# A change to a kernel

A Trainium2 kernel in raw Bass. Each change is traced through the code before it is run; then its result is given, and at the end why.

## The inputs

From the reference program:

~~~python
D_MODEL = 1024
BATCH = 1
SEQ = 256
DEPTH = 2
MLA_HEADS = 8
MLA_NOPE = 64
MLA_ROPE = 32
MLA_V = 64
MLA_QK = MLA_NOPE + MLA_ROPE
MLA_Q_RANK = 256
MLA_KV_RANK = 128
ROPE_THETA = 10000.0
Q_BLOCK = 128
MOBA_HEADS = 8
MOBA_HEAD_DIM = 64
MOBA_W = MOBA_HEADS * MOBA_HEAD_DIM
MOBA_BLOCK = 256
MOBA_TOPK = 3
MOBA_Q_CHUNK = 16
S5_GROUP = 16
S5_GROUPS = D_MODEL // S5_GROUP
S5_STATE = 64
S5_CHUNK = 128
DT_MIN = 1e-3
DT_MAX = 1e-1
D_FF = 4 * D_MODEL
EPS = 1e-6
N_EVEN = (DEPTH + 1) // 2
N_ODD = DEPTH // 2
IN_SIZES = [MLA_Q_RANK, MLA_KV_RANK, MLA_ROPE, MOBA_W, MOBA_W, MOBA_W]
IN_COLS = sum(IN_SIZES)
IN_SPLITS = [int(v) for v in np.cumsum(IN_SIZES)[:-1]]
MIX_WIDTH = MLA_HEADS * MLA_V + MOBA_W
DEPTH_2 = 1
D_MIX = D_MODEL
CONV_CH = D_MIX // 2
CONV_GROUPS = 8
CONV_K = 3
N_HEADS = 8
N_KV_HEADS = 2
HEAD_DIM = 64
ATTN_WIDTH = N_HEADS * HEAD_DIM
KV_WIDTH = N_KV_HEADS * HEAD_DIM
IN_WIDTH = 3 * CONV_CH + ATTN_WIDTH + 2 * KV_WIDTH
WINDOW = 128
BLOCK = 128
def setup_inputs(seed=0):
    out = dict(first_inputs(seed))
    for name, value in second_inputs(seed + 1).items():
        if name != "x":
            out[name + "_2"] = value
    return out
def setup_inputs(seed=0):
    import zlib
    import numpy as np
    out = dict(_drawn_inputs(seed))
    spreads = {}
    factors = {'mix_norm_g': 5.642,
     'g_cq': 8.0,
     'g_ckv': 8.0,
     'g_qn_mla': 8.0,
     'g_kn_mla': 8.0,
     'g_qn_moba': 8.0,
     'g_kn_moba': 8.0,
     'lam_re': 64.0,
     'lam_im': 30.368,
     'log_dt': 34.544,
     'b_re': 40.392,
     'b_im': 41.152,
     'c_re': 42.0,
     'c_im': 40.736,
     'b_ada_2': 3.953,
     'norm1_g_2': 2.674,
     'q_norm_g_2': 8.0,
     'k_norm_g_2': 8.0,
     'sinks_2': 200.0,
     'rel_bias_2': 11.591,
     'conv_out_g_2': 102.439,
     'attn_out_g_2': 100.492,
     'norm2_g_2': 30.16,
     'ffn_norm_g': 4.872,
     'peer_wq_2': 3.788,
     'peer_keys_2': 3.868,
     'peer_u_2': 4.853,
     'peer_v_2': 3.876}
    for name, (base, spread) in spreads.items():
        noise = np.random.default_rng([zlib.crc32(name.encode()), seed]).standard_normal(out[name].shape)
        drawn = base * np.exp(spread * noise) if base else spread * noise
        out[name] = jnp.asarray(drawn.astype(out[name].dtype))
    for name, factor in factors.items():
        out[name] = (out[name] * factor).astype(out[name].dtype)
    return out
~~~

## The kernel

This version passes the check below. Parts that the changes do not touch are left out, as marked.

~~~python
import math
from contextlib import ExitStack
import concourse.bass as bass
from concourse import mybir
import numpy as np
ALU = mybir.AluOpType
ACT = mybir.ActivationFunctionType
AX = mybir.AxisListType
F32 = mybir.dt.float32
F32R = mybir.dt.float32r
U32 = mybir.dt.uint32
I32 = mybir.dt.int32
NEG = -1.0e30
EPS = 1e-6
UNIT = 1024
NRAW = 4
NDEEP = 8
CUT = 512
# ... lines 19 to 25 stand in the diff
OFF_GB = OFF_XR + 2048
OFF_HN = OFF_GB + 2048
OFF_SM = OFF_HN + 2048
def small_layout():
    cols = [("ident", 128), ("mixg", 16), ("lre", 32), ("lim", 32), ("ldt", 32), ("cmask", 128), ("iota", 128), ("bones", 128), ("ones", 1), ("eps", 1),
            ("cos", 32), ("sin", 32), ("iota16", 16), ("starts", 16), ("i32", 32),
# ... lines 32 to 35 left out
    at, out = 0, {}
# ... lines 37 to 40 left out
SML, SMN = small_layout()
# ... lines 42 to 47 left out
    at, out = 0, []
    for first, last, width in ((0, 1, 16), (1, 4, 8), (4, 8, 4), (8, 16, 1)):
# ... lines 50 to 56 left out
        self.sem, self.n, self.at = sem, 0, {}
# ... lines 58 to 66 left out
class Bank(Signal):
    def take(self, e, *use):
        if self.n:
            e.wait_ge(self.sem, self.n)
        self(*use)
# ... lines 72 to 80 left out
    for _ in main:
# ... lines 82 to 92 left out
    for _ in steps:
# ... lines 94 to 97 left out
def build_in(ctx, nc, T, out):
# ... lines 99 to 114 left out
    parts_in = sem("parts_in")
# ... lines 116 to 121 left out
    mm_done = signal("matmul_done")
    u_done = signal("up_units_done")
    bank = [signal(f"bank{i}_empty", Bank) for i in range(8)]
# ... lines 125 to 128 left out
    copied = signal("copied")
# ... lines 130 to 151 left out
    pick_v = signal("pick_vector")
# ... lines 153 to 159 left out
    def V(off, *dims, p0=0, p1=128):
        n = 1
        for d in dims:
            n *= d
        ap = ar[p0:p1, off:off + n]
        if len(dims) == 2:
            ap = ap.rearrange("p (a b) -> p a b", a=dims[0])
        elif len(dims) == 3:
            ap = ap.rearrange("p (a b c) -> p a b c", a=dims[0], b=dims[1])
        return ap
    def sm(name, p1=128):
        o, n = SML[name]
        return ar[0:p1, OFF_SM + o:OFF_SM + o + n]
    def B(ap, shape):
        return ap.to_broadcast(list(shape))
    def pb(i, *dims):
        n = 1
        for d in dims:
            n *= d
        ap = ps[i][:, 0:n]
        if len(dims) == 2:
            ap = ap.rearrange("p (a b) -> p a b", a=dims[0])
        elif len(dims) == 3:
            ap = ap.rearrange("p (a b c) -> p a b c", a=dims[0], b=dims[1])
        return ap
    places = {}
    def stat(name, n):
        if name not in places:
            places[name] = sum(m for _, m in places.values()), n
            assert sum(m for _, m in places.values()) <= NST - 32
        o = OFF_ST + places[name][0]
        return ar[:, o:o + n]
# ... lines 192 to 195 left out
    for layer in range(2):
        plan += [(f"ff1_{layer}", T["w_ff1"][layer, u], UNIT, 2) for u in range(32)]
        plan += [(f"ff2_{layer}", T["w_ff2"][layer, u], UNIT, 2) for u in range(32)]
        if layer == 0:
            plan += [("w_glu", T["w_glu"][u], UNIT, 2) for u in range(16)]
    plan += [("w_qkv", T["w_qkv0"][u], UNIT, 2) for u in range(4)]
    plan += [("w_qkv", T["w_qkv1"][u], 512, 2) for u in range(4)]
    plan += [("w_conv", T["w_conv"][u], UNIT, 2) for u in range(12)]
    plan += [("w_out", T["w_out"][u], UNIT, 2) for u in (0, 2, 3, 4, 6, 1, 7, 5)]
    plan += [("peer_wq", T["peer_wq"][u], UNIT, 2) for u in range(16)]
    plan += [("peer_u", T["peer_u"][u], UNIT, 0) for u in range(128)]
    plan += [("peer_v", T["peer_v"][u], UNIT, 2) for u in range(128)]
    chunks = [(i, c) for i, x in enumerate(plan) for c in range(x[3])]
    end = {}
    for n, (i, _) in enumerate(chunks):
        end[plan[i][0]] = n + 1
    last_cut = {i: n for n, (i, _) in enumerate(chunks)}
    len_of = {name: sum(plan[i][0] == name for i, _ in chunks) for name in end}
    first_u = next(i for i, x in enumerate(plan) if x[0] == "peer_u")
    first_v = next(i for i, x in enumerate(plan) if x[0] == "peer_v")
    DEEP = (23552, OFF_GB + 1024, OFF_HN, OFF_HN + 1024)
    def raw_place(i):
        m = i - first_v
        turn, k = divmod(m, NDEEP)
        if m < 0:
            return OFF_RING + (i % NRAW) * UNIT, ring_in[i % NRAW], i // NRAW + 1, i - NRAW
        if k < NDEEP - NRAW:
            return DEEP[k], deep_in[k], turn + 1, i - NDEEP if turn else None
# ... lines 224 to 230 left out
        _, landed, count, _ = raw_place(i)
# ... lines 232 to 237 left out
        i, _ = chunks[n]
# ... lines 239 to 242 left out
    ident = sm("ident")
# ... lines 244 to 281 left out
    def unit(K, hs, t, qt, kt, d, v, o, bias=None, sink=None, kv_head=None):
        ks = hs if kv_head is None else (kv_head, kv_head)
        return dict(K=K, q=[qt[0:d, h, t * 128:(t + 1) * 128] for h in hs], k=[kt[0:d, h, 0:K] for h in ks],
                    v=v, o=o, bias=bias, sink=sink, less_sink=less_sinks[:, hs[0]:hs[0] + 2])
# ... lines 286 to 316 left out
    def groups(gens):
        first, last = {0: 24, 4: 23, 6: 28, 2: 33}, {4: 29, 0: 28, 6: 32, 2: 37}
# ... lines 319 to 356 left out
    ADA_PARTS = (2, 5, 0, 1, 3, 4)
# ... lines 358 to 362 left out
    def ada_column(n):
        part, k = ADA_PARTS[n // 8], n % 8
# ... lines 365 to 382 left out
    i32, d_rows, g_rows = V(SK, 32), V(SK + 32, 32), V(SK + 64, 32)
# ... lines 384 to 394 left out
    ident4 = sm("ident").rearrange("p (c j) -> p j c", j=4)
# ... lines 396 to 401 left out
    def s5_bent(b):
        return V(OFF_HN + 512 * b, 8, 64)
    def s5_turns(b):
        n = OFF_GB - SROT
        o = SROT - 20480 + 512 * b
        return V(20480, 2, n)[:, :, o:o + 512]
    X = V(0, 128, ND)
# ... lines 409 to 429 stand in the diff
        return 1 + 250 * (n - N_LATE) // (N_PASS - N_LATE)
    qp = V(QP, 16, 256)
    scs = V(SCO, 2, 16, 128)
    keys = V(18432, 16, 128)
    def score_bank(t, b):
        return 2 + (2 * b + 1 - t) % 4
    SEL, SEL2 = 13312, 10240
# ... lines 437 to 441 left out
    PW, PJ = V(SEL2, 128), V(SEL2 + 128, 128)
    PM, PJf = V(SEL2 + 256, 128), V(SEL2 + 384, 128)
    STEP, PX, PY = V(OFF_HN + 1024, 8, 16), V(OFF_HN + 1152, 128), V(OFF_HN + 1280, 128)
    RIA = [V(SEL2 + 512 + 128 * m, 128) for m in range(3)]
    SUM = V(SEL2 + 896, 8)
    TMP = [V(OFF_HN + 256 * m, 256) for m in range(2)]
    PICK_ROWS, PICK_EXP, PICK_END = 12, {1: 18, 0: 53}, {1: 23, 0: 54}
    iaT, ibT, gT = V(OFF_GB, 256), V(OFF_GB + 256, 256), V(OFF_GB + 512, 256)
    nib, ng = V(OFF_GB + 768, 64, 2), V(OFF_GB + 896, 64, 2)
    iota = sm("iota")
    ONES_AT = (OFF_HN, OFF_HN + 1024, 23552)
    def one_hots(s):
        o = ONES_AT[s % len(ONES_AT)]
        return V(o, 4, 128), V(o + 512, 4, 128)
    def one_hot_by(s, k):
        if k == 0:
            return "vector"
        return "pool" if k == 1 or k == 2 and s % 2 else "scalar"
    def spread_steps():
        n_left, s, emptied, known, late, due, queue = 4 * (64 - N_EARLY // 2), 0, 0, N_EARLY // 2, None, [], []
        n_spread = ND // 4
        i, row = 0, N_BETWEEN
# ... lines 464 to 498 left out
    def sync_program(e):
        e.dma_start(V(OFF_SM, SM_FIRST), T["small"][:, 0:SM_FIRST]).then_inc(small_in, 16)
        e.wait_ge(x_in[0], 16)
        for i, (_, source, _, _) in enumerate(plan):
# ... lines 503 to 513 left out
            if i == 2:
                e.dma_start(V(OFF_SM + SM_FIRST, SMN - SM_FIRST), T["small"][:, SM_FIRST:SMN]).then_inc(rest_in, 16)
            elif i == 5:
                e.dma_start(V(RANK, 2, 768), T["w_uq"].rearrange("k p n -> p k n")).then_inc(rank_in, 16)
                e.dma_start(V(RANK + 1536, 1024), T["w_ukv"]).then_inc(rank_in, 16)
    def tensor_program(e):
        at = dict(n=0)
        def mm(o, l, r, start, stop):
            return e.matmul(o, l, r, start=start, stop=stop)
        def three(o, l, r, start, stop):
# ... lines 524 to 666 left out
        def heads_T(src, nh, d, rows, *key):
            for b in range((nh + 3) // 4):
                bk = head_bank(*key, b)
                if b == 0:
                    e.wait_ge(*scaled["heads", rows])
# ... lines 672 to 693 left out
        def attention(name, att, ready):
            def scores(u):
# ... lines 696 to 701 left out
                if c["bias"] is None:
                    if u == 0:
                        e.wait_ge(*copied["mask"])
# ... lines 705 to 956 left out
        def group_rms(c, at_row):
# ... lines 958 to 974 left out
            for n in range(4):
                for g in range(2):
                    ins = mm(pb(bk, 4, 128)[64 * g:64 * g + 64, n, :], B(wide[:, n, g:g + 1], [128, 64]), ident, True, True)
            ins.then_inc(*mm_done("group_wide", c))
            yield
        def scores(b):
# ... lines 981 to 983 left out
            for t in (1, 0):
                bk = score_bank(t, b)
                bank[bk].take(e, "key_scores", t, b)
                for m in range(4):
                    ins = mm(pb(bk, 4, 128)[:, m, :], qp[:, 4 * b + m, t * 128:(t + 1) * 128], keys[:, 4 * b + m, :],
                             True, True)
                ins.then_inc(*mm_done("key_scores", t, b))
        def pick():
            for t in (1, 0):
                for n in range(PICK_END[t]):
                    if t == 1 and n == PICK_ROWS:
                        rows_of_h()
                    yield
                e.wait_ge(*pick_v["gates", t])
                bank[6].take(e, "picked", t)
                for m in range(3):
                    ins = e.transpose(pb(6, 4, 128)[:, m, :], RIA[m], ident)
                ins.then_inc(*turned("picked", t))
                if t == 1:
# ... lines 1003 to 1008 stand in the diff
            w = raw(first_u + u).rearrange("p (k n) -> p k n", k=8)
            e.wait_ge(*raw_in(first_u + u))
            src = hT5
            if u == 0:
                e.wait_ge(*bank[7]["norm", 5])
            elif u == U_COPY:
                e.wait_ge(*copied["u input"])
            if u >= U_COPY:
                src = hU
            if m == 0:
                bank[j % 2].take(e, "u", j)
            for k in range(8):
                ins = mm(pb(j % 2, 2, ND)[:, m, :], w[:, k, :], src[:, k, 0:ND], k == 0, k == 7)
# ... lines 1022 to 1025 left out
        def rows_of_h():
            e.wait_ge(*bank[7]["norm", 5])
            for n in range(4):
                bk, first, half = row_bank[n], 192 + 32 * (n // 2), n % 2
                bank[bk].take(e, "rows", n)
                for k in range(4):
                    for sg in range(4):
                        ins = mm(pb(bk, 4, 128)[32 * sg:32 * sg + 32, k, :], hT5[:, 4 * half + k, first:first + 32],
# ... lines 1034 to 1051 stand in the diff
        def down_T(name):
            for j in range(63):
                hi, both_parts = HQ[j % 4][0], HQB[:, j % 4]
                for m in range(2):
                    first = j == 0 and m == 0
                    if (j, m) in ROW_SUMS:
                        row_sums(*ROW_SUMS[j, m])
                    for hf in range(2):
# ... lines 1060 to 1062 left out
                        for b in ((0, 2, 3, 1) if first else range(4)):
                            k, cols = 4 * hf + b, slice(128 * b, 128 * b + 128)
                            if first:
                                bank[k].take(e, name)
                            mm(pb(k, 2, ND), h[:, cols], both_parts[:, m, :, 0:ND], first, False)
                            ins = mm(pb(k, 2, ND)[:, 0, :], l[:, cols], hi[:, m, 0:ND], False, False)
                        ins.then_inc(*w_used())
            down_T_last(name)
        def down_T_last(name):
# ... lines 1072 to 1078 left out
            for hf in range(2):
                for b in range(4):
                    k, cols = 4 * hf + b, slice(128 * b, 128 * b + 128)
                    for m in range(2):
                        h, l = piece(2 * m + hf)
# ... lines 1084 to 1090 stand in the diff
                for t in range(2):
                    bk = 4 * hf + t
                    for k in range(4 * hf, 4 * hf + 4):
                        e.wait_ge(*bank[k]["peer_v"])
                    bank[bk].take(e, "out", t, hf)
                    for kk in range(4):
                        ins = e.transpose(ps[bk][:, 128 * kk:128 * kk + 128],
                                          row_out[:, 4 * hf + kk, 128 * t:128 * t + 128], ident)
# ... lines 1099 to 1101 left out
        for _ in range(9):
            mm(pb(2, 4, 128)[:, 0, :], zeros, zeros, True, True)
# ... lines 1104 to 1128 left out
        for n, _ in enumerate(steps):
# ... lines 1130 to 1187 left out
    def vector_program(e):
        at = dict(n=0, cut=0, last=end["peer_wq"] - 1)
        def tt(o, a, b, op):
            return e.tensor_tensor(o, a, b, op)
        def ts(o, a, s1, s2, op0, op1=None):
            return e.tensor_scalar(o, a, s1, s2, op0, op1) if op1 is not None else e.tensor_scalar(o, a, s1, None, op0)
        def stt(o, a, s, b, op0, op1):
            return e.scalar_tensor_tensor(out=o, in0=a, scalar=s, in1=b, op0=op0, op1=op1)
# ... lines 1196 to 1222 left out
        def norm_scale(s, t):
# ... lines 1224 to 1227 left out
            ts(scale_at(s)[:, t, :], ident, ss, None, ALU.mult).then_inc(*diagonal("norm", s, t))
# ... lines 1229 to 1283 left out
        def rope_products(src, nh, name):
# ... lines 1285 to 1291 left out
            tt(m[3], x2, c, ALU.mult).then_inc(*roped(name, "products"))
        def rope_sums(src, nh, name):
            x1, x2, m = rope_parts(src, nh)
            e.wait_ge(*roped[name, "products"])
            tt(x1, m[0], m[1], ALU.subtract)
            tt(x2, m[2], m[3], ALU.add).then_inc(*roped(name))
        def heads_sum(n, d, sq_at, event):
            r = stat(f"heads {event}", n)
            e.wait_ge(*squared["heads", event])
            e.tensor_reduce(r, V(sq_at, n, d), AX.X, ALU.add).then_inc(*stats("heads_sum", event))
            e.wait_ge(*stats["heads_sum", event])
            ts(r, r, 1.0 / d, EPS, ALU.mult, ALU.add).then_inc(*stats("heads_var", event))
        def heads_scale(src, n, d, event):
# ... lines 1305 to 1308 left out
            tt(src, src, B(r.unsqueeze(2), [128, n, d]), ALU.mult).then_inc(*scaled("heads", event))
# ... lines 1310 to 1347 left out
        def attention(name, att):
            def mask(u):
# ... lines 1350 to 1353 left out
                if c["bias"] is None:
                    e.tensor_reduce(nm, sp, AX.X, ALU.max, negate=True).then_inc(*masked(name, u))
# ... lines 1356 to 1366 left out
            def norm(u):
# ... lines 1368 to 1370 left out
                else:
                    e.wait_ge(*exped[name, u])
                    tt(dn, dn, att.SE[:, u, :], ALU.add).then_inc(*shared(name, "sum", u))
                    e.wait_ge(*shared[name, "sum", u])
# ... lines 1375 to 1384 left out
                    e.tensor_copy(att.p(u), pb(bk, att.units[u]["K"] // 64, 128)).then_inc(bank[bk].sem, 1)
# ... lines 1386 to 1391 left out
        def add_to_x(bk, t, j, event, gate=None):
# ... lines 1393 to 1444 left out
        def ada_end():
            e.wait_ge(*ada_v["piece", N_ADA - 1])
            mod = modT.rearrange("p r k -> p (r k)")
            tt(mod, mod, sm("bada"), ALU.add).then_inc(*ada_v("mod"))
            tt(last_gate, last_gate, sm("bgate"), ALU.add).then_inc(*ada_v("last gate"))
# ... lines 1450 to 1464 left out
        def ffn(layer, side=iter(())):
# ... lines 1466 to 1485 left out
            e.memset(stat(f"norm{s + 1}", 5)[:, 2:3], EPS).then_inc(*stats("eps", s + 1))
# ... lines 1487 to 1506 left out
        def s5_tables():
# ... lines 1508 to 1545 left out
            for h in range(2):
                tt(skip[h], B(i32.unsqueeze(1), [128, 16, 32]),
                   B(d_rows[:, 16 * h:16 * h + 16].unsqueeze(2), [128, 16, 32]), ALU.mult).then_inc(*tab_v("skip", h))
# ... lines 1549 to 1553 left out
            e.tensor_copy(Ei[:, :, 1:2], trow(FI).unsqueeze(2)).then_inc(*tab_v("turn", 0))
# ... lines 1555 to 1583 left out
            for jj in range(4):
                rows = slice(32 * jj, 32 * jj + 32)
# ... lines 1586 to 1671 left out
        def conv_chunk(c):
# ... lines 1673 to 1677 left out
            stt(y[:, 1:256], cg[:, 0:255], cw[:, 1, c:c + 1], y[:, 1:256], ALU.mult, ALU.add).then_inc(*conv_v("tap1", c))
            e.wait_ge(*conv_v["tap1", c])
            stt(y[:, 2:256], cg[:, 0:254], cw[:, 0, c:c + 1], y[:, 2:256], ALU.mult, ALU.add).then_inc(*conv_v("tap0", c))
# ... lines 1681 to 1745 left out
        def pick(t):
            if t == 0:
                e.wait_ge(*pick_v["gates", 1])
# ... lines 1749 to 1781 left out
            stt(PX, PM, 40.0, PX, ALU.is_ge, ALU.add).then_inc(*pick_v("place sum", t))
            e.wait_ge(*pick_v["place sum", t])
# ... lines 1784 to 1791 left out
            for which, pf, row, op in ((0, PM, "starts", ALU.is_ge), (1, PJf, "iota16", ALU.is_equal)):
                if which == 1:
                    e.wait_ge(*pick_v["split_f", t])
                for q in range(2):
                    r, h4 = slice(64 * q, 64 * q + 64), slice(4 * q, 4 * q + 4)
                    tt(EQ[:, r, :], B(pf[:, r].unsqueeze(2), [128, 64, 16]),
                       B(sm(row).unsqueeze(1), [128, 64, 16]), op).then_inc(*pick_v("eq", t, which, q))
# ... lines 1799 to 1807 left out
                    if t == 0 and which == 0 and q == 0:
                        e.wait_ge(*mm_done["parts"])
                        e.wait_ge(*pick_v["rows"])
                    e.tensor_reduce(RIA[which][:, r], EQ[:, r, :], AX.X, ALU.add).then_inc(*pick_v("sum", t, which, q))
                    e.wait_ge(*pick_v["sum", t, which, q])
                    yield
            R3 = RIA[2].rearrange("p (h k) -> p h k", h=8)
            tt(R3, TV, B(TV[:, :, 0:1], [128, 8, 16]), ALU.subtract).then_inc(*pick_v("less_max", t))
            yield
            e.wait_ge(*exped["gates", t])
            e.tensor_reduce(SUM, R3, AX.X, ALU.add).then_inc(*pick_v("gate_sum", t))
# ... lines 1819 to 1821 left out
            tt(R3, R3, B(SUM.unsqueeze(2), [128, 8, 16]), ALU.mult).then_inc(*pick_v("gates", t))
# ... lines 1823 to 1827 left out
        def one_hot(s):
            oa, ob = one_hots(s)
            if s >= len(ONES_AT):
                e.wait_ge(*mm_done["spread", s - len(ONES_AT)])
# ... lines 1832 to 1846 left out
        def u_late(j, to):
            bk = j % 2
            w = V(OFF_SCR, 2, 256)[:, :, 0:to]
            xs = X[:, 2 * j:2 * j + 2, :]
            e.wait_ge(*bank[bk]["u", j])
            tt(xs[:, :, 0:to], xs[:, :, 0:to], w, ALU.mult).then_inc(*gated("u", j))
        def row_indices():
            for g in range(2):
                old, s = slice(64 + 32 * g, 96 + 32 * g), slice(32 * g, 32 * g + 32)
                for sg in range(4):
# ... lines 1857 to 1883 stand in the diff
                own = slice(ROW_FIRST[g], ROW_FIRST[g + 1])
                products = row_a[:, own]
                e.wait_ge(*bent["rows", g])
                tt(products, products, row_g[:, own], ALU.mult).then_inc(*rows_v("gated", g))
                e.wait_ge(*rows_v["gated", g])
            e.wait_ge(gather_in[n % 4], 16 * (n // 4 + 1))
            if kind == "u":
                ins = e.scalar_tensor_tensor(out=slot, in0=slot, scalar=1.0, in1=row_h[g], op0=ALU.mult,
                                             op1=ALU.mult, accum_out=a)
            elif p in ROW_FIRST:
                ins = ts(row_acc[g], slot, a, None, ALU.mult)
            else:
                e.wait_ge(*rows_v["pass", nth["v", p - 1]])
                ins = stt(row_acc[g], slot, a, row_acc[g], ALU.mult, ALU.add)
# ... lines 1898 to 1906 left out
        for ks, last in (((0,), 0), ((1,), 1), ((2, 3), 2), ((4, 5), 3)):
# ... lines 1908 to 1912 left out
        for k, _ in enumerate(lin_tok()):
            if k == 4:
                mean_square(0)
            elif k == 5:
                e.wait_ge(*got_rest)
                for n, d in (("gqmla", 96), ("gqmoba", 64), ("qng", 64)):
                    ts(sm(n), sm(n), float(d) ** -0.5, None, ALU.mult).then_inc(*gains(n))
                ts(less_sinks, sm("sinks"), -1.0, None, ALU.mult).then_inc(*gains("sinks"))
# ... lines 1921 to 1934 left out
        for k, _ in enumerate(lin_tok()):
            next(side, None)
            if k == 6:
                e.wait_ge(w_used.sem, end["w_in3"])
                e.tensor_copy(mask_r, B(sm("cmask").unsqueeze(1), [128, 2, 128])).then_inc(*masked("mask"))
        run(side)
        for n, _ in enumerate(attention("mixer0", mla_moba)):
# ... lines 1942 to 1945 left out
        for _ in range(3):
# ... lines 1947 to 1952 left out
        stt(gsc, modT[:, 1, :], 1.0, sm("n1g"), ALU.add, ALU.mult).then_inc(*gains("norm1"))
# ... lines 1954 to 1974 left out
        stt(gsc, modT[:, 3, :], 1.0, sm("n2g"), ALU.add, ALU.mult).then_inc(*gains("norm2"))
# ... lines 1976 to 1985 left out
        for i, _ in enumerate(pick(0)):
# ... lines 1987 to 2016 left out
        for k in range(8):
            e.wait_ge(*copied["row_out", k])
# ... lines 2019 to 2026 left out
    def scalar_program(e):
        at = dict(n=0, cut=0, last=end["peer_wq"] - 1)
        def act(o, a, f, **k):
            return e.activation(o, a, f, **k)
        def copy(o, a):
            return e.activation(o, a, ACT.Copy)
# ... lines 2033 to 2035 left out
        def cut_ahead():
            while at["cut"] <= min(at["n"] + AHEAD, at["last"]):
# ... lines 2038 to 2043 left out
                copy(cut_places(n)[0], raw_piece(n)).then_inc(*hi_cut())
# ... lines 2045 to 2082 left out
        def norm(s, gain, shift):
# ... lines 2084 to 2087 left out
            for k in range(8):
                if k % 2 == 0:
                    e.wait_ge(*shifted["norm", s, k])
                    copy(HH[:, k, :], hT[:, k, :]).then_inc(*ahi_cut("norm", s, k))
# ... lines 2092 to 2094 left out
                else:
                    e.wait_ge(*bank[4 + k // 2]["norm", s])
                    copy(HH[:, k, :], hT[:, k, :]).then_inc(*ahi_cut("norm", s, k))
# ... lines 2098 to 2111 left out
        def in_block(j, cut=0):
            n = in_w[j]
            def done():
                e.wait_ge(w_used.sem, end[f"w_in{j}"])
                if j == 3:
                    copy(ident_r, ident).then_inc(*copied("mask"))
                if j == 0:
                    e.wait_ge(*stats["norm_rs", 0])
                for t in range(2):
                    act(proj[:, t, 512 * j:512 * j + n], pb(in_bank[j] + t, n), ACT.Copy,
                        scale=stat("norm0", 3)[:, t:t + 1]).then_inc(bank[in_bank[j] + t].sem, 1)
# ... lines 2123 to 2137 left out
        def rank_rows():
            for hf in range(2):
                e.wait_ge(*mm_done["ukv", hf])
                for t in range(2):
                    bk = 6 * t + hf
                    copy(kv[:, t, hf * 512:(hf + 1) * 512], pb(bk, 512)).then_inc(bank[bk].sem, 1)
# ... lines 2144 to 2148 left out
            for t in range(2):
                for hf in range(2):
                    bk = 2 + 2 * t + hf
                    copy(qm[:, t, hf * 384:(hf + 1) * 384], pb(bk, 384)).then_inc(bank[bk].sem, 1)
# ... lines 2153 to 2160 left out
        def scale_heads(src, n, d, sq_at, event, before=None):
# ... lines 2162 to 2180 left out
        def prepare():
# ... lines 2182 to 2186 left out
            ins.then_inc(*copied("mla k"))
            yield
            e.wait_ge(*copied["mla k"])
# ... lines 2190 to 2216 left out
        def attention(name, att):
# ... lines 2218 to 2230 left out
            def probs(u):
                bk = 2 + u % 2
                if u % 2 == 1 or name != "mixer0":
# ... lines 2234 to 2236 left out
                    copy(att.p(u), pb(bk, att.units[u]["K"] // 64, 128)).then_inc(bank[bk].sem, 1)
            def result(u):
                bk = 4 + u % 2
                e.wait_ge(*mm_done[name, "values", u])
                if name == "mixer0":
                    copy(att.units[u]["o"][0], ps[bk][:, 0:128]).then_inc(*ahi_cut("mixed0", u))
                else:
                    copy(att.units[u]["o"], ps[bk][:, 0:128]).then_inc(bank[bk].sem, 1)
# ... lines 2245 to 2259 left out
        def ada_fetch(n):
            if n < N_ADA:
                if n >= 4:
                    e.wait_ge(*ada_v["piece", n - 4])
                e.dma_start(ada_slot(n), T["w_ada"][n]).then_inc(ada_in[n % 4], 16)
        def cut_pair(name, j, src, ready):
# ... lines 2266 to 2268 left out
            copy(HQ[j % 4][0][:, :, 0:src.shape[2]], src).then_inc(*ahi_cut(name, j))
# ... lines 2270 to 2397 left out
        def s5_decay(b):
# ... lines 2399 to 2401 left out
            copy(decay[b % 2][:, :, 1:64],
                 B(trow(R4)[:, 8 * b:8 * b + 8].unsqueeze(2), [128, 8, 63])).then_inc(*tab_a("decay", b))
        def s5():
            def chunks_u(b):
                bk = 6 + b % 2
                e.wait_ge(*mm_done["s5_u", b])
                copy(chunk_u[:, 8 * b:8 * b + 8, :], pb(bk, 8, 64)).then_inc(bank[bk].sem, 1)
# ... lines 2409 to 2424 left out
        def gelu_high(b):
            e.wait_ge(*mm_done["s5_turned", b])
            copy(HH[:, 2 * b:2 * b + 2, :], pb(6 + b % 2, 2, 256)).then_inc(*ahi_cut("glu", b))
        def glu():
            for j in range(2):
                def gates(j=j):
                    e.wait_ge(w_used.sem, end["w_glu"] - 16 + 8 * j)
                    for t in range(2):
# ... lines 2433 to 2435 left out
                        act(V(OFF_HN + 1024 * t, 512), pb(bk, 512), ACT.Sigmoid).then_inc(bank[bk].sem, 1)
# ... lines 2437 to 2447 left out
        def qkv(j, n, begun=0):
            def done():
                e.wait_ge(w_used.sem, end["w_qkv"] - 8 * (1 - j))
                for t in range(2):
                    copy(pj2[:, t, 512 * j:512 * j + n], pb(2 * j + t, n)).then_inc(bank[2 * j + t].sem, 1)
            return lin_tok(done, begun)
        def conv():
            for j in range(6):
# ... lines 2456 to 2459 left out
                copy(cvT[:, 2 * j:2 * j + 2, :], pb(bk, 2, 256)).then_inc(bank[bk].sem, 1)
# ... lines 2461 to 2480 left out
        def group_rms(c, src, at_row, ready):
# ... lines 2482 to 2487 left out
            act(r, pb(bk, 8), ACT.Sqrt, bias=sm("eps")).then_inc(bank[bk].sem, 1)
# ... lines 2489 to 2493 left out
            copy(HH[:, c:c + 2, :], src).then_inc(*ahi_cut("mixed1", c))
        def pick():
            R3 = RIA[2].rearrange("p (h k) -> p h k", h=8)
            for t in (1, 0):
# ... lines 2498 to 2504 stand in the diff
                e.wait_ge(*pick_v["less_max", t])
                act(R3, R3, ACT.Exp).then_inc(*exped("gates", t))
                for _ in range(PICK_END[t] + 1 - PICK_EXP[t]):
                    yield
        def scores(b):
            for t in (1, 0):
                bk = score_bank(t, b)
                e.wait_ge(*mm_done["key_scores", t, b])
                copy(scs[:, t, 4 * b:4 * b + 4, :], pb(bk, 4, 128)).then_inc(bank[bk].sem, 1)
        def one_hot(s):
            oa, ob = one_hots(s)
            if s >= len(ONES_AT):
                e.wait_ge(*mm_done["spread", s - len(ONES_AT)])
# ... lines 2518 to 2528 left out
        def copy_rest(waiting):
            for s, cols in waiting:
                if cols < 128:
# ... lines 2532 to 2534 left out
                    copy(X[:, cols:128, 4 * s:4 * s + 4], gv[:, cols:128, :]).then_inc(bank[bk].sem, 1)
            waiting.clear()
        def u_early(j):
            e.wait_ge(*u_done["unit", 2 * j + 1])
            act(X[:, 2 * j:2 * j + 2, :], pb(j % 2, 2, ND), ACT.Gelu_apprx_tanh).then_inc(bank[j % 2].sem, 1)
        scratch = dict(used=None)
        def u_late(j, to):
            bk = j % 2
            e.wait_ge(*u_done["unit", 2 * j + 1])
            if to < ND:
                ins = act(X[:, 2 * j:2 * j + 2, to:ND], pb(bk, 2, ND)[:, :, to:ND], ACT.Gelu_apprx_tanh)
            if to > 0:
                if scratch["used"] is not None:
                    e.wait_ge(*gated["u", scratch["used"]])
                scratch["used"] = j
                ins = act(V(OFF_SCR, 2, 256)[:, :, 0:to], pb(bk, 2, ND)[:, :, 0:to], ACT.Gelu_apprx_tanh)
# ... lines 2551 to 2557 stand in the diff
        def row_gelu(g):
            products = row_a[:, ROW_FIRST[g]:ROW_FIRST[g + 1]]
            e.wait_ge(*rows_v["pass", nth["u", ROW_FIRST[g + 1] - 1]])
            act(products, products, ACT.Gelu_apprx_tanh).then_inc(*bent("rows", g))
        for t in range(2):
            e.dma_start(xr[:, t, :], T["x"][128 * t:128 * t + 128, :]).then_inc(x_in[t], 16)
        for k, last in ((0, 1), (2, 2), (4, 3)):
            cut_x(0, (k, k + 1))
            at["last"] = last
            cut_ahead()
        at["last"] = end["peer_wq"] - 1
        cut_x(0, (6, 7))
        for k, _ in enumerate(in_block(0)):
# ... lines 2571 to 2602 left out
        for _ in range(3):
# ... lines 2604 to 2633 left out
        for j in range(8):
# ... lines 2635 to 2638 left out
            copy(qp[:, 2 * j:2 * j + 2, :], pb(j % 2, 2, 256)).then_inc(bank[j % 2].sem, 1)
# ... lines 2640 to 2645 left out
                next(side, None)
            u_early(j)
        run(side)
        e.wait_ge(*turned["picked", 0])
        for h in range(2):
# ... lines 2651 to 2657 stand in the diff
            elif j == 1:
                e.wait_ge(*gated["u", 63])
        for what, *a in spread_steps():
            if what == "units":
                copy_rest(waiting)
            elif what == "row" and a[0] in after_products:
                row_gelu(after_products[a[0]])
            elif what == "cut":
                at["last"] = end["peer_wq"] + 1
                cut_ahead()
            elif what == "first":
                copy_rest(waiting)
                cut_pair("peer_v", 0, X[:, 0:2, :], ready)
            elif what == "ones":
# ... lines 2672 to 2679 left out
        for k in range(8):
# ... lines 2681 to 2683 left out
            act(row_out[:, k, ND:256], ps[k][:, 2 * ND:2 * ND + N_ROWS], ACT.Copy,
                scale=last_gate[:, k:k + 1]).then_inc(*copied("row_out", k))
# ... lines 2686 to 2691 left out
    def gpsimd_program(e):
        def tt(o, a, b, op):
            return e.tensor_tensor(o, a, b, op)
# ... lines 2695 to 2803 left out
        e.dma_start(V(SROT, 1024), T["b5"]).then_inc(ssm_in, 16)
        e.dma_start(V(SOWN + 2048, 512), T["g5"]).then_inc(ssm_in, 16)
        e.dma_start(V(SROT + 1024, 1024), T["c5"]).then_inc(ssm_in, 16)
        e.dma_start(V(SK, 100), T["k5"]).then_inc(ssm_in, 16)
# ... lines 2808 to 2817 left out
        e.dma_start(V(OFF_GB, 1024), T["gb"]).then_inc(gate_bias_in, 16)
        e.dma_start(cond_rows, T["c_rows"]).then_inc(cond_in, 16)
        e.wait_ge(*mm_done["s5_y", 3])
        e.dma_start(V(WB, 2048), T["wbias"]).then_inc(win_in, 16)
        e.dma_start(V(WB + 2048, 256), T["wmask"]).then_inc(win_in, 16)
# ... lines 2823 to 2827 left out
        for u in range(2):
            e.dma_start(keys[:, 8 * u:8 * u + 8, :], T["keys"][u].rearrange("p (a b) -> p a b", a=8)).then_inc(keys_in, 16)
# ... lines 2830 to 2832 left out
            e.wait_ge(*bank[6 + j % 2]["conv", j])
            tt(cg, cg, hh, ALU.mult).then_inc(*conv_p("product", c))
            e.wait_ge(*conv_v["tap0", c])
            tt(y, y, bg, ALU.mult).then_inc(*conv_p("gated", c))
# ... lines 2837 to 2843 stand in the diff
            if n >= 4:
                e.wait_ge(*rows_v["pass", n - 4])
            e.indirect_dma_start(row_slot(n), None, T[f"{kind}_rows"],
                                 bass.IndirectOffsetOnAxis(ap=row_at[:, p:p + 1].bitcast(U32), axis=0)
                                 ).then_inc(gather_in[n % 4], 16)
        def one_hot(s):
            oa, ob = one_hots(s)
            if s >= len(ONES_AT):
                e.wait_ge(*mm_done["spread", s - len(ONES_AT)])
# ... lines 2853 to 2857 left out
        e.wait_ge(*pick_v["rows"])
# ... lines 2859 to 2878 left out
    for _, program in programs:
# ... lines 2880 to 2915 left out
def _arrays(a):
# ... lines 2917 to 2931 left out
    sml["i32"] = np.tile(np.eye(32, dtype=f), (4, 1))
# ... lines 2933 to 2976 left out
    own = (p[:, None] // 64 == np.arange(2)[None, :]).astype(f)
# ... lines 2978 to 2984 left out
    dist = p[:, None] + 128 - np.arange(256)[None, :]
    r["wbias"] = a["rel_bias_2"][_bucket(np.maximum(dist, 0))].transpose(0, 2, 1).reshape(128, 2048)
    r["wmask"] = np.where((dist >= 0) & (dist < 128), 0.0, NEG).astype(f)
    r["peer_wq"] = _units_T(a["peer_wq_2"][0])
    r["keys"] = a["peer_keys_2"][0].transpose(3, 1, 0, 2).reshape(128, 2, 1024).transpose(1, 0, 2)
# ... lines 2990 to 2998 stand in the diff
def kernel(**inputs):
    import concourse.bacc as _bacc
    from concourse import mybir as _mybir
    from concourse.bass_utils import run_bass_kernel_spmd as _run
    nc = _bacc.Bacc("TRN2", target_bir_lowering=False, num_devices=1)
    arrays = _arrays({k: np.asarray(v) for k, v in inputs.items()})
    T = {}
    feed = {}
    for name, v in arrays.items():
        feed[f"in_{name}"] = v
        T[name] = nc.dram_tensor(f"in_{name}", v.shape, _mybir.dt.from_np(v.dtype), kind="ExternalInput").ap()
    out = nc.dram_tensor("out_0", (1, 256, 1024), F32, kind="ExternalOutput").ap()
    build(nc, T, out)
    r = _run(nc, [feed], core_ids=[0])
    return r.results[0]["out_0"]
~~~

## The check

Each version is built for the chip and then run in the instruction-level simulator with its race detector on. The run must end, and the outputs must be finite and agree with the reference within bounds. A version can fail by a data race, a semaphore race, a deadlock, NaN or inf, wrong values, a read of memory that it has not written, or a refusal by the build. The simulator fills memory that was never written with NaN and refuses most reads of bytes that still belong to an earlier tile.

## Change 1, to the kernel above

~~~diff
--- before.py
+++ after.py
@@ -19,7 +19,9 @@
 NHL = 4
 AHEAD = 3
 N_EARLY = 42
-ND = 176
+ND = 168
+LAST_ROWS = 8
+LAST_PARTS = 128 // LAST_ROWS
 OFF_X = 0
 OFF_RING = 32768
 OFF_XR = OFF_RING + NRAW * UNIT
@@ -409,21 +411,23 @@
     hT5 = V(20480, 8, 256)
     QP, SCO = 28672, 24576
     hU = V(SCO, 8, ND)
-    row_h = [V(SCO + 2048, 1024), V(SCO + 3072, 1024), V(128 * ND, 1024)]
+    row_h = [V(SCO + 2048, 1024), V(SCO + 3072, 1024), V(22528, 1024), V(128 * ND, 1024)]
     row_acc, row_out = row_h, V(0, 8, 256)
-    ROW_SUMS = {(24, 0): (0, 16), (58, 0): (1, 48)}
-    ROW_FIRST = (0, 32, 64, 80)
-    N_ROWS = ROW_FIRST[3]
-    row_at, row_g, row_a = [stat(f"rows {n}", N_ROWS) for n in ("at", "gates", "products")]
-    part_rows, part_own, part_sum = sm("cmask"), sm("bones")[:, 0:8], sm("bones")[:, 8:72]
-    part_h = V(12288, 8, 128)
+    ROW_FIRST = (0, 32, 64, 80, 80 + LAST_ROWS)
+    ROW_SUMS = {(24, 0): (0, LAST_ROWS + 16), (48, 0): (1, LAST_ROWS + 48), (60, 0): (2, LAST_ROWS)}
+    N_ROWS = ROW_FIRST[4]
+    row_g, row_a = [stat(f"rows {n}", N_ROWS) for n in ("gates", "products")]
+    row_at = V(OFF_SM + SML["lre"][0], 96)[:, 0:N_ROWS]
+    part_rows, part_own, part_sum = sm("cmask"), sm("bones")[:, 0:8], sm("bones")[:, 8:24]
+    last_own, last_sum = sm("bones")[:, 24:24 + LAST_PARTS], sm("bones")[:, 24 + LAST_PARTS:24 + LAST_PARTS + LAST_ROWS]
+    part_h, last_h = V(12288, 8, 128), V(8192, 8, 128)
     passes = [("u", p) for p in range(N_ROWS)] + [("v", p) for p in range(N_ROWS)]
     nth = {x: n for n, x in enumerate(passes)}
-    N_PASS, N_FIRST, N_BETWEEN, N_LATE, N_ONES = len(passes), 16, 23, 92, 3
+    N_PASS, N_FIRST, N_BETWEEN, N_LATE, N_ONES = len(passes), 16, 23, 100, 3
     U_COPY = N_EARLY + 4
     def row_group(p):
-        return sum(p >= f for f in ROW_FIRST[1:3])
-    row_bank = (6, 7, 2, 3, 4, 5)
+        return sum(p >= f for f in ROW_FIRST[1:4])
+    row_bank = (6, 7, 2, 3, 4, 5, 6, 7)
     def row_slot(g):
         return V(QP + 1024 * (g % 4), 1024)
     def pass_step(n):
@@ -1003,6 +1007,9 @@
                     e.wait_ge(parts_in, 32)
                     bank[7].take(e, "parts")
                     mm(pb(7, 384), part_rows, V(SEL2 + 512, 384), True, True).then_inc(*mm_done("parts"))
+                    bank[5].take(e, "last parts")
+                    mm(pb(5, 384), B(ident[:, ND - 128:ND - 128 + LAST_ROWS].unsqueeze(1), [128, LAST_PARTS, LAST_ROWS]),
+                       V(SEL2 + 512, 384), True, True).then_inc(*mm_done("last parts"))
                 yield
         def u_unit(j, m):
             u = 2 * j + m
@@ -1034,18 +1041,18 @@
                                  ident, True, True)
                 ins.then_inc(*mm_done("rows", n))
             e.wait_ge(*copied["part input"])
-            for n in range(4, 6):
-                bk = row_bank[n]
+            for n in range(4, 8):
+                bk, h = row_bank[n], part_h if n < 6 else last_h
                 bank[bk].take(e, "rows", n)
                 for k in range(4):
-                    ins = mm(pb(bk, 4, 128)[:, k, :], part_h[:, 4 * (n % 2) + k, :], ident, True, True)
+                    ins = mm(pb(bk, 4, 128)[:, k, :], h[:, 4 * (n % 2) + k, :], ident, True, True)
                 ins.then_inc(*mm_done("rows", n))
         def row_sum(g, at, k):
             n, o = ROW_FIRST[g + 1] - ROW_FIRST[g], 2 * ND + at
             if k == 0:
                 e.wait_ge(*rows_v["pass", nth["v", ROW_FIRST[g + 1] - 1]])
             mm(ps[k][:, o:o + n], row_acc[g][:, 128 * k:128 * k + 128],
-               sm("i32") if g < 2 else part_sum[:, 48:64], False, False)
+               (sm("i32"), sm("i32"), part_sum, last_sum)[g], False, False)
         def row_sums(g, at):
             for k in range(8):
                 row_sum(g, at, k)
@@ -1084,7 +1091,7 @@
                         mm(pb(k, 2, ND)[:, 0, :], l[:, cols], hi[:, m, 0:ND], False, False)
                         ins = mm(pb(k, 2, ND), h[:, cols], both_parts[:, m, :, 0:ND], False, m == 1)
                         if m == 0:
-                            row_sum(2, 0, k)
+                            row_sum(3, 0, k)
                     ins.then_inc(*mm_done("down bank", k))
         def back_to_tokens():
             for hf in range(2):
@@ -1857,27 +1864,37 @@
                     new, cols = slice(32 * sg, 32 * sg + 32), slice(32 * sg, 32 * sg + 32)
                     stt(row_a[new, s], RIA[1][old, cols], 128.0, RIA[0][old, cols], ALU.mult, ALU.add)
                     e.tensor_copy(row_g[new, s], RIA[2][old, cols])
-            s = slice(64, 80)
+            s, last = slice(64, 80), slice(80, N_ROWS)
             own, three = V(OFF_HN + 512, 3, 8, 16), V(OFF_HN + 896, 3, 16)
+            own2, three2 = V(9216, 3, LAST_PARTS, LAST_ROWS), V(9600, 3, LAST_ROWS)
             e.wait_ge(*mm_done["parts"])
             for m in range(3):
                 ins = tt(own[:, m], pb(7, 3, 128)[:, m, :].rearrange("p (a b) -> p a b", a=8),
                          B(part_own.unsqueeze(2), [128, 8, 16]), ALU.mult)
             ins.then_inc(bank[7].sem, 1)
+            e.wait_ge(*mm_done["last parts"])
+            ins = tt(own2, pb(5, 3, LAST_PARTS, 128 // LAST_PARTS),
+                     B(last_own.unsqueeze(1).unsqueeze(3), [128, 3, LAST_PARTS, 128 // LAST_PARTS]), ALU.mult)
+            ins.then_inc(bank[5].sem, 1)
             e.wait_ge(*bank[7]["parts"])
             for m in range(3):
                 ins = e.tensor_reduce(three[:, m, :], own[:, m].rearrange("p a b -> p b a"), AX.X, ALU.add)
             ins.then_inc(*pick_v("parts"))
+            e.wait_ge(*bank[5]["last parts"])
+            e.tensor_reduce(three2, own2.rearrange("p m a b -> p m b a"), AX.X, ALU.add).then_inc(*pick_v("last parts"))
             e.wait_ge(*pick_v["parts"])
             stt(row_a[:, s], three[:, 1, :], 128.0, three[:, 0, :], ALU.mult, ALU.add)
-            e.tensor_copy(row_g[:, s], three[:, 2, :]).then_inc(*pick_v("row_numbers"))
+            e.tensor_copy(row_g[:, s], three[:, 2, :])
+            e.wait_ge(*pick_v["last parts"])
+            stt(row_a[:, last], three2[:, 1, :], 128.0, three2[:, 0, :], ALU.mult, ALU.add)
+            e.tensor_copy(row_g[:, last], three2[:, 2, :]).then_inc(*pick_v("row_numbers"))
             e.wait_ge(*pick_v["row_numbers"])
             e.tensor_copy(row_at.bitcast(U32), row_a).then_inc(*pick_v("rows"))
         def row_pass(n):
             kind, p = passes[n]
             g, slot, a = row_group(p), row_slot(n), row_a[:, p:p + 1]
             if n == 0:
-                for k in range(6):
+                for k in range(8):
                     e.wait_ge(*bank[row_bank[k]]["rows", k])
                 e.wait_ge(*pick_v["rows"])
             if kind == "v" and p in ROW_FIRST:
@@ -2498,7 +2515,10 @@
                 for n in range(PICK_EXP[t]):
                     if t == 1 and n == PICK_ROWS - 2:
                         copy(part_h.rearrange("p k (a b) -> p k a b", a=8),
-                             B(hT5[:, :, ND:ND + 16].unsqueeze(2), [128, 8, 8, 16])).then_inc(*copied("part input"))
+                             B(hT5[:, :, 176:192].unsqueeze(2), [128, 8, 8, 16]))
+                        copy(last_h.rearrange("p k (a b) -> p k a b", a=LAST_PARTS),
+                             B(hT5[:, :, ND:176].unsqueeze(2),
+                               [128, 8, LAST_PARTS, LAST_ROWS])).then_inc(*copied("part input"))
                     if t == 1 and n == PICK_ROWS + 4:
                         rows_of_h()
                     yield
@@ -2551,7 +2571,7 @@
             ins.then_inc(bank[bk].sem, 1)
         def rows_of_h():
             e.wait_ge(*pick_v[("axis", 1, 14), 4, 1])
-            for n in range(6):
+            for n in range(8):
                 e.wait_ge(*mm_done["rows", n])
                 half = slice(512 * (n % 2), 512 * (n % 2) + 512)
                 copy(row_h[n // 2][:, half], pb(row_bank[n], 512)).then_inc(bank[row_bank[n]].sem, 1)
@@ -2651,7 +2671,7 @@
             ins = copy(hU[:, 4 * h:4 * h + 4, :], hT5[:, 4 * h:4 * h + 4, 0:ND])
         ins.then_inc(*copied("u input"))
         waiting = []
-        after_products = {nth["u", ROW_FIRST[g + 1] - 1] + 2: g for g in range(3)}
+        after_products = {nth["u", ROW_FIRST[g + 1] - 1] + 2: g for g in range(4)}
         def ready(j):
             if j == 0:
                 e.wait_ge(*gated["spread", ND // 4 - 1])
@@ -2837,7 +2857,7 @@
         for c in (6, 2):
             e.wait_ge(*mm_done["group_wide", c])
         e.dma_start(part_rows, T["part_rows"]).then_inc(parts_in, 16)
-        e.dma_start(sm("bones")[:, 0:72], T["part_own"]).then_inc(parts_in, 16)
+        e.dma_start(sm("bones")[:, 0:24 + LAST_PARTS + LAST_ROWS], T["part_own"]).then_inc(parts_in, 16)
         lows(5)
         def gather(n):
             kind, p = passes[n]
@@ -2990,9 +3010,11 @@
     u = a["peer_u_2"][0].reshape(128, 128, 8, 128)
     r["peer_u"] = u.transpose(1, 3, 2, 0).reshape(128, 128, 1024)
     r["peer_v"] = a["peer_v_2"][0].reshape(128, 128, 1024).transpose(1, 0, 2)
-    r["part_rows"] = (p[:, None] == ND - 128 + p[None, :] % 16).astype(f)
+    r["part_rows"] = (p[:, None] == 48 + p[None, :] % 16).astype(f)
     r["part_own"] = np.concatenate([p[:, None] // 16 == np.arange(8)[None, :],
-                                    ND - 128 + p[:, None] % 16 == np.arange(64)[None, :]], 1).astype(f)
+                                    p[:, None] % 16 == np.arange(16)[None, :],
+                                    p[:, None] // LAST_ROWS == np.arange(LAST_PARTS)[None, :],
+                                    p[:, None] % LAST_ROWS == np.arange(LAST_ROWS)[None, :]], 1).astype(f)
     r["u_rows"] = a["peer_u_2"][0].reshape(128, 128, 1024).transpose(1, 0, 2).reshape(16384, 1024)
     r["v_rows"] = r["peer_v"].reshape(16384, 1024)
     return {k: np.ascontiguousarray(v) for k, v in r.items()}
~~~

### Trace

1. The diff, hunk by hunk:
- Constants: `ND` 176 to 168; `LAST_ROWS` 8; `LAST_PARTS` 16.
- Buffers: `row_h` gains a fourth 1024-column buffer; `ROW_FIRST` (0, 32, 64, 80, 88); `row_at` moves onto `lre`; `part_sum` shrinks; `last_own`, `last_sum` and `last_h` appear; `row_bank` has 8 entries; `N_LATE` is 100.
- Tensor `pick`: a matmul into bank 5, "last parts".
- Tensor `rows_of_h`: n runs 4 to 7, with banks 6 and 7 used again.
- `row_sum` and the last call: four groups.
- Vector `row_indices`: `own2`, `three2`, and columns 80:88 of `row_a` and `row_g`. `row_pass` waits for all 8 entries of `row_bank`.
- Scalar: copies into `part_h` and `last_h`; `rows_of_h` for n = 0 to 7; four gelu groups.
- Pool DMA of 48 columns; host arrays `part_rows` and `part_own`.

2. Do the host arrays match the device slices? `part_own` has 8 + 16 + 16 + 8 = 48 columns. The DMA writes 24 + 16 + 8 = 48. The slices are 0:8, 8:24, 24:40 and 40:48, and `bones` has 128. The four boundaries agree.

3. Are the selected tokens right? `ident[:, 40:48]` repeated 16 times puts row 40 + p % 8 on partition p. For t = 1 that is token 168 + p % 8. `part_rows` picks row 48 + p % 16, tokens 176 to 191. The inputs `hT5[:, :, ND:176]` (8 tokens) and `hT5[:, :, 176:192]` (16) agree with both.

4. Is the new vector arithmetic well shaped? `pb(5, 3, 16, 8)` is three dims over 384 columns. `last_own` becomes [128, 1, 16, 1] and spreads to [128, 3, 16, 8]. The reduce over a gives [128, 3, 8], which fits the 8 columns 80:88. `own2` covers 9216 to 9600 and `three2` 9600 to 9624. The product is VectorE with one PSUM tensor input, which is legal. The product is waited for through `bank[5]["last parts"]`, and the sum through `pick_v["last parts"]`. These are closed.

5. `row_at` on `lre`: 32 + 32 + 32 = 96 adjacent columns, of which 88 are used. These are the state-space parameters, whose readers are mostly left out; no printed line reads them late.

6. Output columns of the row sums: base 2 * 168 = 336. Group 3 is at 336 to 344, group 2 at 344 to 360, group 0 at 360 to 392, group 1 at 392 to 424. The end is 336 + 88 = 424, under 512. The token order is 168, 176, 192, 224, so `row_out[:, k, ND:256]` receives 88 columns in order. The selectors `(sm("i32"), sm("i32"), part_sum, last_sum)[g]` have widths 32, 32, 16 and 8.

7. Do `last_h` and `own2` meet early X? N_EARLY = 42 units of 168 columns end at 7056. `last_h` is 8192 to 9216, and `own2` starts there. `SEL2` starts at 10240. No printed overlap with early X.

8. Banks 6 and 7 for n = 6, 7: each `take` waits for that bank's latest count, which includes the scalar copy of rows 2 or earlier rows 0 and 1. The scalar side copies n = 0 first, so bank 6 is freed by its copy. The tensor side blocks at n = 6 until the scalar reaches `rows_of_h`. Does the scalar's own path there need the tensor engine? Between pick steps it runs `u_early(j)`, which waits for units. The interleaving loop is partly left out, so this stays unresolved, but where the buffers of the next step lie does not depend on it.

9. Where do the `row_h` buffers lie? `row_h = [V(SCO + 2048, 1024), V(SCO + 3072, 1024), V(22528, 1024), V(128 * ND, 1024)]`. The first two are 26624 to 27648 and 27648 to 28672. The third is 22528 to 23552, exactly where it stood when 128 * 176 = 22528. The fourth is 128 * 168 = 21504 to 22528.
Who else holds 21504 to 22528? `hT5 = V(20480, 8, 256)` covers 20480 to 22528. Its index k starts at 20480 + 256k, so k = 4 to 7 is exactly 21504 to 22528. The new buffer is the second half of `hT5`.

10. Is `hT5` dead when the fourth buffer is written? The scalar engine writes it in `rows_of_h` at n = 6 and 7: `copy(row_h[n // 2][:, half], pb(row_bank[n], 512))`. That call stands in `pick` under `t == 1 and n == PICK_ROWS + 4`, so step 16 of the first token half.
`hU` is filled only after `e.wait_ge(*turned["picked", 0])`, by `copy(hU[:, 4 * h:4 * h + 4, :], hT5[:, 4 * h:4 * h + 4, 0:ND])`. That belongs to t = 0, later in the same scalar program. With h = 1 it reads the overwritten k = 4 to 7.
On the tensor engine, `u_unit` has `src = hT5` for every u below `U_COPY` = 46, and reads `src[:, k, 0:ND]` for k = 0 to 7. So `hT5` is live on both engines.

11. Is the scalar write ordered with the tensor reads? Before it the scalar waits on `mm_done["rows", n]`. That covers tensor reads up to the row matmuls. Later units wait on `raw_in`, and on `bank[j % 2].take(e, "u", j)`, which asks for the scalar's release of unit pair j − 2. After `u_early(j)`, pairs j + 1 and j + 2 can therefore be running while the scalar is in `rows_of_h`. Middle case: with `u_early(5)` done, pairs 6 and 7 may read columns 21504 to 22528. No semaphore makes the copies wait for those reads, and `copied["u input"]` is asked for only at u = 46. Engines order themselves only through semaphores, as the Trainium skill's architecture overview states, so this is an unordered read and write of SBUF.

12. Could the units be late enough to be ordered after the write? Then they would read row copies in place of hidden values, giving finite wrong products. The `hU` copy is wrong on every schedule too. The remaining hunks (`after_products` for 4 groups, `row_pass` waiting for all 8 entries of `row_bank`) are consistent: group 3's last product is pass 87.

13. Weighing. The fourth row buffer lands on live `hT5`. Its values are certainly damaged, and the race detector meets the unordered scalar write against the tensor reads of units before any output is compared. The forecast is a data race, with wrong values as the second possibility.

Verdict before the run: it fails with a data race (chance of passing: 3 in 100).

### Result

The version was refused by the build.

~~~text
AssertionError: matmul: the stationary operand (lhsT) lowers to [[44863, 128], [0, 16], [1, 8]], which must be a [K, M] pattern with exactly one free dimension (got 3 dims including the partition dim); slice or rearrange lhsT so its free dims merge (the compiler back end: "RHS AP can only have one free dimension")
  line 2919, in _: tensor_program(e)
  line 1169, in tensor_program: next(side, None)
  line 1011, in pick: mm(pb(5, 384), B(ident[:, ND - 128:ND - 128 + LAST_ROWS].unsqueeze(1), [128, LAST_PARTS, LAST_ROWS]),
  line 526, in mm: return e.matmul(o, l, r, start=start, stop=stop)
~~~

## Trying a fix

The build refuses the "last parts" matmul because its stationary operand `B(ident[:, ND - 128:ND - 128 + LAST_ROWS].unsqueeze(1), ...)` lowers to `[[44863, 128], [0, 16], [1, 8]]`: 16 repeats at step 0 cannot merge with 8 columns at step 1. A repair can supply 128 real columns; the scalar engine can write them beside `last_h`, under the signal `copied["part input"]`. Steps 9 to 11 hold: columns 21504 to 22528 are live `hT5`, so the input rows need another place than the sums. `DEEP[1]` has no printed use before `peer_v`; its load then must wait for the last u pass. Step 8 also matters: tensor step 12 waits for scalar step 16, between which `u_early` likely needs later units, a deadlock. Later steps for rows 6 and 7 break that cycle.

~~~diff
--- before.py
+++ after.py
@@ -412,6 +412,6 @@
     QP, SCO = 28672, 24576
     hU = V(SCO, 8, ND)
-    row_h = [V(SCO + 2048, 1024), V(SCO + 3072, 1024), V(22528, 1024), V(128 * ND, 1024)]
-    row_acc, row_out = row_h, V(0, 8, 256)
+    row_h = [V(SCO + 2048, 1024), V(SCO + 3072, 1024), V(22528, 1024), V(OFF_GB + 1024, 1024)]
+    row_acc, row_out = row_h[0:3] + [V(128 * ND, 1024)], V(0, 8, 256)
     ROW_FIRST = (0, 32, 64, 80, 80 + LAST_ROWS)
     ROW_SUMS = {(24, 0): (0, LAST_ROWS + 16), (48, 0): (1, LAST_ROWS + 48), (60, 0): (2, LAST_ROWS)}
@@ -422,4 +422,5 @@
     last_own, last_sum = sm("bones")[:, 24:24 + LAST_PARTS], sm("bones")[:, 24 + LAST_PARTS:24 + LAST_PARTS + LAST_ROWS]
     part_h, last_h = V(12288, 8, 128), V(8192, 8, 128)
+    last_rows = V(9728, 128)
     passes = [("u", p) for p in range(N_ROWS)] + [("v", p) for p in range(N_ROWS)]
     nth = {x: n for n, x in enumerate(passes)}
@@ -505,4 +506,6 @@
         e.wait_ge(x_in[0], 16)
         for i, (_, source, _, _) in enumerate(plan):
+            if i == first_v + 1:
+                e.wait_ge(*rows_v["pass", nth["u", N_ROWS - 1]])
             _, landed, _, before = raw_place(i)
             if i == 1:
@@ -998,4 +1001,6 @@
                     if t == 1 and n == PICK_ROWS:
                         rows_of_h()
+                    if t == 1 and n == PICK_ROWS + 6:
+                        part_rows_of_h(6, 8)
                     yield
                 e.wait_ge(*pick_v["gates", t])
@@ -1009,6 +1014,5 @@
                     mm(pb(7, 384), part_rows, V(SEL2 + 512, 384), True, True).then_inc(*mm_done("parts"))
                     bank[5].take(e, "last parts")
-                    mm(pb(5, 384), B(ident[:, ND - 128:ND - 128 + LAST_ROWS].unsqueeze(1), [128, LAST_PARTS, LAST_ROWS]),
-                       V(SEL2 + 512, 384), True, True).then_inc(*mm_done("last parts"))
+                    mm(pb(5, 384), last_rows, V(SEL2 + 512, 384), True, True).then_inc(*mm_done("last parts"))
                 yield
         def u_unit(j, m):
@@ -1042,5 +1046,7 @@
                 ins.then_inc(*mm_done("rows", n))
             e.wait_ge(*copied["part input"])
-            for n in range(4, 8):
+            part_rows_of_h(4, 6)
+        def part_rows_of_h(first, last):
+            for n in range(first, last):
                 bk, h = row_bank[n], part_h if n < 6 else last_h
                 bank[bk].take(e, "rows", n)
@@ -2517,13 +2523,17 @@
                         copy(part_h.rearrange("p k (a b) -> p k a b", a=8),
                              B(hT5[:, :, 176:192].unsqueeze(2), [128, 8, 8, 16]))
+                        copy(last_rows.rearrange("p (a b) -> p a b", a=LAST_PARTS),
+                             B(ident[:, ND - 128:ND - 128 + LAST_ROWS].unsqueeze(1), [128, LAST_PARTS, LAST_ROWS]))
                         copy(last_h.rearrange("p k (a b) -> p k a b", a=LAST_PARTS),
                              B(hT5[:, :, ND:176].unsqueeze(2),
                                [128, 8, LAST_PARTS, LAST_ROWS])).then_inc(*copied("part input"))
                     if t == 1 and n == PICK_ROWS + 4:
-                        rows_of_h()
+                        rows_of_h(0, 6)
                     yield
                 e.wait_ge(*pick_v["less_max", t])
                 act(R3, R3, ACT.Exp).then_inc(*exped("gates", t))
-                for _ in range(PICK_END[t] + 1 - PICK_EXP[t]):
+                for n in range(PICK_END[t] + 1 - PICK_EXP[t]):
+                    if t == 1 and n == 2:
+                        rows_of_h(6, 8)
                     yield
         def scores(b):
@@ -2570,7 +2580,7 @@
                 ins = act(V(OFF_SCR, 2, 256)[:, :, 0:to], pb(bk, 2, ND)[:, :, 0:to], ACT.Gelu_apprx_tanh)
             ins.then_inc(bank[bk].sem, 1)
-        def rows_of_h():
+        def rows_of_h(first, last):
             e.wait_ge(*pick_v[("axis", 1, 14), 4, 1])
-            for n in range(8):
+            for n in range(first, last):
                 e.wait_ge(*mm_done["rows", n])
                 half = slice(512 * (n % 2), 512 * (n % 2) + 512)
~~~

The selector now has one free dimension, 128 columns at 9728, filled before `copied["part input"]`. The fourth input buffer no longer touches `hT5`, and `row_acc[3]` is first written at pass 168. Scalar step 16 frees banks 6 and 7 before tensor step 18 takes them; scalar step 20 frees them again before step 23. The main risk is an unprinted user of `OFF_GB + 1024`, of 9728 to 9856, or an interleaving other than the step numbers suggest. Chance of passing: 50 in 100.

The patched version passed the check.

The pass confirms that the plain 128-column operand builds and that the whole version runs clean in the simulator; it was not run on a chip. The patch cures the fault. The new buffer place, the load wait and the later rows 6 and 7 were not tested one by one, and the deadlock, called likely from a left-out interleaving, was never run. The wait holds the `DEEP[1]` load, and the loads that follow it in `sync_program`, until pass 87 is done. The try's "no printed use before `peer_v`" is not exact: the second half of the view that `s5_turns(b)` returns starts at `OFF_GB + 512 * b`, so for b = 2 it covers the start of `DEEP[1]`. Its calls are left out, and that they end before the rows are copied there rests on the clean run.

## Why change 1 failed

The deciding rule comes from the message: a stationary operand is a [K, M] pattern whose free dims merge into one. Two free dims with counts above 1 merge only if the outer step equals the inner count times the inner step, here 8, and a repeat has step 0. Before the change the printed stationaries kept to it: `part_rows` is a plain table, and `B(wide[:, n, g:g + 1], [128, 64])` has one free dim of step 0.

On a chip. The build refuses this version, so no program exists and nothing reaches a chip.

The trace in hindsight. Step 3 dealt with the operand only as mathematics: "`ident[:, 40:48]` repeated 16 times puts row 40 + p % 8 on partition p". It took for granted that TensorE accepts the view. Step 4 tested legality for the VectorE product alone. The neighbouring `part_rows` matmul gets its repetition from a loaded table, which was the hint.

Steps 9 and 10 count the overlap correctly, but the build stopped before it could show. The patched version does not have it: the u passes read the fourth buffer at `OFF_GB + 1024`, and of the row buffers only the v sums in `row_acc[3]` use 21504 to 22528, long after `hT5` is dead.

Step 8 names "the scalar copy of rows 2" for banks 6 and 7, but `row_bank` puts rows 2 in bank 2; rows 0 and 1 used those two banks. It left the wait between the two engines unresolved, and no run of the unsplit rows settles it. Step 11's pairs 6 and 7 after `u_early(5)` were chosen without a printed line that places them beside the scalar `rows_of_h`. Step 13 ranked the overlap first without testing the new matmul against the builder.

To carry over. When a change passes a broadcast or rearranged view as the stationary operand of a matmul, write out its step and count pairs and check that the free dims merge into one. Do this before ranking any fault that only a run could show.
